# A change to a kernel

A Trainium2 kernel in raw Bass. Each change is traced through the code before it is run; then its result is given, and at the end why.

## The inputs

From the reference program:

~~~python
D_MODEL = 1024
BATCH = 1
SEQ = 512
DEPTH = 2
DEC_BATCH = 8
DEC_SEQ = 1
PAST_LEN = 4096
PAGE_SIZE = 128
N_BRANCH = 4
BR_WIDTH = D_MODEL // N_BRANCH
HEAD_DIM = 64
N_HEADS = BR_WIDTH // HEAD_DIM
RW_H = N_HEADS
RET_H = N_HEADS
GDN_H = N_HEADS
HG_H = N_HEADS
RW_LORA_W = D_MODEL // 16
RW_LORA_A = D_MODEL // 16
RW_LORA_G = D_MODEL // 8
RW_COLS = 3 * BR_WIDTH + RW_LORA_W + RW_LORA_A + RW_LORA_G
RW_GN_EPS = 64e-5
RET_COLS = 4 * BR_WIDTH
ROPE_BASE = 10000.0
GDN_CONV = 4
GDN_CONV_CH = 3 * BR_WIDTH
GDN_COLS = 4 * BR_WIDTH + 2 * GDN_H
HG_COLS = 4 * BR_WIDTH
GATE_COLS = N_BRANCH * D_MODEL
OFF_RET = RW_COLS
OFF_GDN = OFF_RET + RET_COLS
OFF_HG = OFF_GDN + GDN_COLS
OFF_GATE = OFF_HG + HG_COLS
IN_COLS = OFF_GATE + GATE_COLS
D_FF = ((8 * D_MODEL + 3 * 256 - 1) // (3 * 256)) * 256
CHUNK = 64
NORM_EPS = 1e-6
kernel_name = 'hybrid_rwkv7_retnet_gdn_hgrn2_step'
~~~

The reference program's inputs, by name, type and shape:

~~~text
x_prompt: float32 [1, 512, 1024]
x_sample: float32 [8, 1, 1024]
c_prompt: float32 [1, 1024]
c_sample: float32 [8, 1024]
state_rwkv: float32 [2, 8, 4, 64, 64]
state_rwkv_shift: float32 [2, 8, 1, 1024]
state_ret: float32 [2, 8, 4, 64, 64]
state_gdn: float32 [2, 8, 4, 64, 64]
state_gdn_conv: float32 [2, 8, 3, 768]
state_hgrn: float32 [2, 8, 4, 64, 64]
ada_w: float32 [2, 1024, 6144]
ada_b: float32 [2, 6144]
norm_mix_w: float32 [2, 1024]
w_in: float32 [2, 1024, 8200]
rw_mu: float32 [2, 1024]
rw_w0: float32 [2, 256]
rw_w2: float32 [2, 64, 256]
rw_a0: float32 [2, 256]
rw_a2: float32 [2, 64, 256]
rw_g2: float32 [2, 128, 256]
rw_k_k: float32 [2, 256]
rw_k_a: float32 [2, 256]
rw_r_k: float32 [2, 4, 64]
rw_ln_w: float32 [2, 256]
rw_ln_b: float32 [2, 256]
gdn_conv_w: float32 [2, 4, 768]
gdn_a_log: float32 [2, 4]
gdn_dt_bias: float32 [2, 4]
gdn_norm_w: float32 [2, 64]
hg_lb_logits: float32 [2, 256]
hg_norm_w: float32 [2, 256]
w_branch: float32 [2, 4, 256, 1024]
w_out: float32 [2, 1024, 1024]
norm_ffn_w: float32 [2, 1024]
w_gate_up: float32 [2, 1024, 5632]
w_down: float32 [2, 2816, 1024]
final_norm_w: float32 [1024]
~~~

## The kernel

This version passes the check below. Parts that the changes do not touch are left out, as marked.

~~~python
from contextlib import ExitStack
import numpy as np
import concourse.bass as bass
from concourse import mybir
F32 = mybir.dt.float32
F32R = mybir.dt.float32r
U8 = mybir.dt.uint8
ALU = mybir.AluOpType
ACT = mybir.ActivationFunctionType
AX_X = mybir.AxisListType.X
P128 = 128
D = 1024
KT = D // P128
SEQ, DEC = 512, 8
TT = SEQ + DEC
HALF = TT // 2
# ... lines 17 to 22 stand in the diff
NMOD = 1 + DEC
RING = 4
LEVELS = 7
NSLOT = 8
HG, RW, GD, RT = range(4)
PLACE = {RW: 0, RT: 1, GD: 2, HG: 3}
NEXP = -float(np.exp(-0.5))
def columns(*named):
    at, out = 0, {}
# ... lines 32 to 35 left out
PARAMS, NPARAM = columns(
# ... lines 37 to 46 left out
N_ADA_FIRST = 2 * KT
ADA_STEP = 4
N_COND = ADA_STEP * P128
QUARTER = P128 // 4
# ... lines 51 to 61 stand in the diff
def plan_layer():
    def gates(n):
# ... lines 64 to 77 left out
    plan = project(HG)
# ... lines 79 to 87 left out
def first_modulation():
    pairs = [(m, m + ADA_STEP) for m in range(0, N_ADA_FIRST, 2 * ADA_STEP)]
    return [(kind, m) for pair in pairs for kind in ("ada", "turn") for m in pair]
def wall_tiles():
    tiles = [("ada", m) for m in range(N_ADA_FIRST)]
    for kind, n, m in plan_layer():
        if kind == "ada":
            tiles += [("ada", m + j) for j in range(ADA_STEP)]
        if kind in ("proj", "gate"):
# ... lines 97 to 101 left out
class Count:
    def __init__(self):
        self.n = {}
    def next(self, sem):
        self.n[sem.num] = self.n.get(sem.num, 0) + 1
        return self.n[sem.num]
def build(nc, xt, wall, wbranch, wsmall, params, lora, cond, consts, masks, rope, rettab, logits, fnorm, shift,
          convst, states, y_out, pst_out, sst_out, shift_out, conv_out, xsave):
    plan = plan_layer()
    ctx = ExitStack()
    with ctx:
        def sb(name, shape, dt=F32):
            return ctx.enter_context(nc.sbuf_tensor(name, shape, dt))
# ... lines 115 to 119 left out
        def placed(name, at, shape, dt=F32):
# ... lines 121 to 126 left out
        PJ = placed("PJ", at_pj, [P128, 2, 8, TT])
# ... lines 128 to 135 left out
        X = sb("X", [P128, KT, TT])
        MG = X
# ... lines 138 to 142 left out
        GT = sb("GT", [P128, TT])
        CN = sb("CN", [P128, NCONST])
        MK = sb("MK", [P128, LEVELS + 1, P128], U8)
# ... lines 146 to 155 left out
        SHI = sb("SHI", [P128, 8, DEC])
        SHO = sb("SHO", [P128, 8, NMOD])
# ... lines 158 to 163 stand in the diff
        EM = sb("EM", [P128, 2, NC])
        EC = sb("EC", [P128, 2, NC])
# ... lines 166 to 170 left out
        WK = arena[:, 0:at_tok].rearrange("p (w t i) -> p w t i", w=NSLOT, t=2)
        TK = arena[:, at_tok:at_scores].rearrange("p (w c t i) -> p w c t i", w=3, c=NC, t=2)
# ... lines 173 to 179 stand in the diff
        TA = SCF[:, 0:1024].rearrange("p (b v) -> p b v", v=HD)
        TB = SCF[:, 1024:2048].rearrange("p (b v) -> p b v", v=HD)
        ROPE = WK[:, 5]
        RTB = WK[:, 7].rearrange("p t i -> p (t i)")[:, 0:N_RET]
# ... lines 184 to 189 stand in the diff
        dec2 = [mx[:, 2 * j:2 * j + 2, :].rearrange("p k (b v) -> p (k b) v", v=HD) for j in range(2)]
        H_parts, MG_parts, AF_parts = ({"hi": a, "lo": b} for a, b in ((H_hi, H_lo), (MG_hi, MG_lo), (AF_hi, AF_lo)))
        RK, RB, AK, MT = (SC[:, k] for k in range(4))
        GAM = AK
        def cst(name):
            a, n = CONSTS[name]
            return CN[:, a:a + n]
# ... lines 197 to 205 left out
        def chunked(x):
            return x[:, :, 0:SEQ].rearrange("p t (c i) -> p t c i", c=NC)
        def units(x, n=8):
            return x.unsqueeze(1).to_broadcast([P128, n, P128])
        def matrices(x):
            return x.rearrange("p t i -> p (t i)")[:, 0:1024].rearrange("p (u i) -> p u i", u=8)
        def halves(x, lv, late):
            return x.rearrange("p u (n h i) -> p u n h i", h=2, i=1 << lv)[:, :, :, late, :]
        def packed(x, lv):
            return x.rearrange("p u (n i) -> p u n i", i=1 << lv)
        def dec(x):
            return x[:, :, SEQ:TT]
        def di(i):
# ... lines 219 to 226 stand in the diff
        def pj(n, j):
            return PJ[:, n % 2, 2 * j:2 * j + 2, :]
# ... lines 229 to 238 left out
        gemm_done, evac = s["gemm_done"], [s["evac0"], s["evac1"]]
        gate_used, gate_ready = s["gate_used"], s["gate_ready"]
        mix_done_v, mix_done_a = s["mix_done_v"], s["mix_done_a"]
        operands_v, operands_a = s["operands_v"], s["operands_a"]
        for_scalar, for_vector = s["for_scalar"], s["for_vector"]
        vector_step, scalar_step = s["vector_step"], s["scalar_step"]
        small_loaded, state_free, state_loaded = s["small_loaded"], s["state_free"], s["state_loaded"]
# ... lines 246 to 261 left out
        top, total = WK[:, 0, 0, 8:10], WK[:, 0, 0, 24:26]
        MKF = SCF[:, 0:(LEVELS + 1) * P128].rearrange("p (l i) -> p l i", l=LEVELS + 1)
        with nc.Block() as blk:
            @blk.sync
            def _(sp):
# ... lines 267 to 271 left out
            def _(dve):
                count = Count()
                def step(ins):
                    ins.then_inc(init_step, 1)
                    dve.wait_ge(init_step, count.next(init_step))
# ... lines 277 to 284 left out
                step(dve.tensor_copy(total, LE[:, 0, :]))
                for l in range(1, DEPTH):
# ... lines 287 to 292 stand in the diff
                step(dve.memset(CS[:, :], 0.0))
                step(dve.tensor_tensor(CSK, CI, CG, ALU.mult))
                step(dve.tensor_reduce(PICK[:, :], cst("ident").rearrange("p (c n) -> p n c", c=4)[:, 0:NMOD, :], AX_X, ALU.add))
            @blk.scalar
            def _(act):
# ... lines 298 to 300 left out
                act.activation(LE, LE, ACT.Exp).then_inc(init_act, 1)
        nc.all_engine_barrier()
        with nc.Fori(0, DEPTH) as layer:
# ... lines 304 to 339 left out
            consumer, at = [-1] * N_ADA_FIRST, []
            for x, (kind, n, m) in enumerate(plan):
                if kind in ("proj", "gate"):
                    at.append(x)
                if kind in ("proj", "gate", "ada"):
                    consumer += [x] * (ADA_STEP if kind == "ada" else 1)
            mixing = len(at)
# ... lines 347 to 352 stand in the diff
                if j >= 2:
                    engine.wait_ge(*last_use[splits[j - 2][0]])
            @blk.sync
            def _(sp):
# ... lines 357 to 364 left out
                def load_tile(i):
                    if i >= RING:
                        sp.wait_ge(*last_use[i - RING])
                    sp.dma_start(ring[:, i % RING], wall_l[i]).then_inc(ring_full[i % RING], 16)
# ... lines 369 to 391 left out
            def _(pool):
                zero = cst("zero").unsqueeze(2).to_broadcast([P128, 8, P128])
                pool.wait_ge(small_loaded, 80)
                pool.tensor_tensor(wsm_hi[:, :, :], wsm[:, :, :], zero[:, :, 0:64], ALU.add).then_inc(beta_split, 1)
                pool.wait_ge(beta_split, 1)
                pool.tensor_tensor(wsm_lo[:, :, :], wsm[:, :, :], wsm_hi[:, :, :].bitcast(F32), ALU.subtract
# ... lines 398 to 403 stand in the diff
                        scalar_made += 1
                        pool.wait_ge(hi_made, scalar_made)
                    else:
                        pool.tensor_tensor(hi, ring[:, i % RING], zero, ALU.add).then_inc(pool_step, 1)
# ... lines 408 to 411 left out
            def _(pe):
                count = Count()
                used = [0, 0]
                def operands(most=FILL, sem=operands_v):
                    fill(most)
                    pe.wait_ge(sem, count.next(sem))
                def ring_tile():
                    i = used[0]
                    used[0] += 1
                    pe.wait_ge(ring_full[i % RING], 16 * (i // RING + 1))
                    return ring[:, i % RING]
                def bank():
                    g = used[1]
                    used[1] += 1
                    if g >= 2:
                        pe.wait_ge(evac[g % 2], g // 2)
# ... lines 428 to 451 left out
                def gate(n, m):
# ... lines 453 to 521 left out
                def feature_sums():
# ... lines 523 to 525 left out
                    ins.then_inc(mix_done_a, 1)
# ... lines 527 to 534 left out
                def to_tokens(j, src):
                    for t in range(2):
                        for c in range(NC):
                            ins = pe.transpose(mx[:, 2 * j + t, CH * c:CH * (c + 1)], src[:, t, CH * c:CH * (c + 1)],
                                               cst("ident"))
                    return ins
                def scores(j, cp, kk, qq):
                    for t in range(2):
                        for ci in range(2):
                            for e in range(2):
                                c = slice(CH * (2 * cp + ci), CH * (2 * cp + ci + 1))
                                r = slice(HD * e, HD * (e + 1))
                                x = CH * (2 * t + ci)
# ... lines 548 to 577 stand in the diff
                    V, K, B = TK[:, 0, c], TK[:, 1, c], TK[:, 2, c]
                    Vh = V.rearrange("p t i -> p (t i)")
                    state = ((SM, SN) if n == RW else (S, SM))[c % 2]
                    operands(FILL_CHUNK)
                    if n in (RW, GD):
# ... lines 583 to 588 left out
                        ins.then_inc(mix_done_v, 1)
# ... lines 590 to 592 left out
                        ins.then_inc(mix_done_v, 1)
                        operands(FILL_CHUNK)
                    if c % 2:
                        pe.wait_ge(operands_a, count.next(operands_a))
# ... lines 597 to 602 left out
                    ins.then_inc(mix_done_v, 1)
# ... lines 604 to 616 left out
                    ins.then_inc(mix_done_a, 1)
                    if c % 2:
                        operands(FILL_SHORT, operands_a)
                def samples(n):
# ... lines 621 to 631 left out
                    ins.then_inc(mix_done_v, 1)
                    yield
                def rms_out():
                    operands()
                    head_sums(WK[:, 1]).then_inc(mix_done_a, 1)
                    yield
                    yield
                def hgrn():
# ... lines 640 to 645 left out
                    to_tokens(1, WK[:, 3]).then_inc(mix_done_v, 1)
                    yield
                    for cp in range(2):
                        for lv in range(LEVELS + 1):
                            operands()
                            if lv == 0:
                                scores(lv % 2, cp, pj(HG, 1), pj(HG, 0)).then_inc(mix_done_v, 1)
                            else:
                                scores(lv % 2, lv % 2, WK[:, 6], WK[:, 5]).then_inc(mix_done_v, 1)
# ... lines 655 to 660 left out
                def rwkv():
# ... lines 662 to 664 left out
                    for k, t in ((0, 6), (1, 6), (2, 7)):
                        operands(FILL, operands_a)
                        over_pair(lambda tt: LO[:, k, P128 * tt:P128 * (tt + 1)],
                                  lambda tt: PJ[:, 1, t, :]).then_inc(mix_done_a, 1)
                    yield
                    operands()
                    head_sums(WK[:, 4]).then_inc(mix_done_a, 1)
                    yield
                    operands()
                    head_sums(WK[:, 4]).then_inc(mix_done_v, 1)
                    yield
                    yield
                    operands()
                    to_tokens(0, pj(RW, 2))
# ... lines 679 to 685 stand in the diff
                        scores(1, cp, WK[:, 1], WK[:, 6]).then_inc(mix_done_v, 1)
                        yield
                        operands()
# ... lines 689 to 695 stand in the diff
                    yield from samples(RW)
                    operands()
                    head_sums(WK[:, 3]).then_inc(mix_done_v, 1)
                    yield
                    operands()
                    head_sums(WK[:, 0]).then_inc(mix_done_a, 1)
                    yield
                    yield
                def gdn():
                    for _ in range(6):
                        yield
                    for _ in range(2):
                        operands()
                        head_sums(WK[:, 0]).then_inc(mix_done_a, 1)
                        yield
                    operands()
                    over_pair(lambda t: CN[0:4, CONSTS["sel"][0] + P128 * t:CONSTS["sel"][0] + P128 * (t + 1)],
                              lambda t: AB[0:4, :]).then_inc(mix_done_v, 1)
                    operands()
                    over_pair(lambda t: CN[32:36, CONSTS["sel"][0] + P128 * t:CONSTS["sel"][0] + P128 * (t + 1)],
                              lambda t: AB[32:36, :]).then_inc(mix_done_v, 1)
                    yield
                    yield
                    operands()
                    to_tokens(0, WK[:, 2])
# ... lines 721 to 728 stand in the diff
                            for e in range(2):
                                ins = pe.matmul(mx[:, e, 256 * t:256 * (t + 1)], cst(("row0", "row64")[e]),
                                                WK[:, 3, t, 256 * cp:256 * (cp + 1)], start=True, stop=True)
                        ins.then_inc(mix_done_v, 1)
                        yield
                        operands()
# ... lines 735 to 741 stand in the diff
                    yield from samples(GD)
                    yield from rms_out()
                def retention():
                    for j in range(2):
                        operands()
                        over_pair(lambda t: cst("rot"), lambda t: pj(RT, j)[:, t, :]).then_inc(mix_done_v, 1)
# ... lines 748 to 750 left out
                    to_tokens(1, WK[:, 3]).then_inc(mix_done_v, 1)
                    yield
                    for cp in range(2):
                        operands()
                        scores(0, cp, pj(RT, 1), pj(RT, 0)).then_inc(mix_done_v, 1)
# ... lines 756 to 777 left out
                for m in range(KT):
                    for _ in large(MG_parts, due=None if m else (lambda k: pe.wait_ge(x_ready, k + 1))):
# ... lines 780 to 803 left out
            def _(act):
                count = Count()
                g = [0]
                def step(ins, sem=scalar_step):
                    ins.then_inc(sem, 1)
                    act.wait_ge(sem, count.next(sem))
                def from_vector():
                    act.wait_ge(for_scalar, count.next(for_scalar))
                def products():
                    act.wait_ge(mix_done_a, count.next(mix_done_a))
                def rsqrt(out, src, scale, eps, sem=for_vector):
                    step(act.activation(out, src, ACT.Ln, scale=scale, bias=cst(eps)))
                    step(act.activation(out, out, ACT.Exp, scale=-0.5), sem)
# ... lines 817 to 822 left out
                def take_modulation(n, m):
                    src, done = large_done(N_COND)
                    act.activation(AD[n][m // ADA_STEP % 2], src[:, 0, :], ACT.Copy).then_inc(done, 1)
# ... lines 826 to 835 left out
                def round_weights():
# ... lines 837 to 840 left out
                    if j < len(splits):
                        wait_for_tile(act, j)
                        act.activation(w_hi[:, j % 2], ring[:, splits[j][0] % RING], ACT.Copy).then_inc(hi_made, 1)
                def load_states(n):
                    act.wait_ge(state_free, n + 1)
# ... lines 846 to 860 left out
                def take_chunk(c, out):
                    products()
# ... lines 863 to 875 stand in the diff
                    step(act.activation(q4(WK[:, 1]), q4(WK[:, 1]), ACT.Exp, scale=-0.5))
                    dst = pj(n, 3) if n == HG else WK[:, 2]
# ... lines 878 to 880 left out
                def hgrn():
                    load_states(HG)
                    x = pj(HG, 1)
                    act.wait_ge(evac[0], (g[0] + 1) // 2)
                    act.wait_ge(evac[1], g[0] // 2)
# ... lines 886 to 914 left out
                    yield from rms_out(HG)
                def rwkv():
# ... lines 917 to 922 stand in the diff
                    from_vector()
                    step(act.activation(PJ[0:64, 1, 6, :], PJ[0:64, 1, 6, :], ACT.Tanh))
# ... lines 925 to 944 left out
                    step(act.activation(WK[:, 6, :, p], WK[:, 6, :, p], ACT.Exp))
# ... lines 946 to 951 stand in the diff
                        yield from inverse()
# ... lines 953 to 963 left out
                def gdn():
# ... lines 965 to 967 left out
                    act.wait_ge(evac[0], (g[0] + 1) // 2)
                    act.wait_ge(evac[1], g[0] // 2)
# ... lines 970 to 992 left out
                    step(act.activation(WK[:, 5, :, p], WK[:, 3, :, p], ACT.Exp))
# ... lines 994 to 1000 stand in the diff
                        yield
# ... lines 1002 to 1031 left out
                for x, (kind, n, m) in enumerate(plan):
# ... lines 1033 to 1038 left out
                    elif kind == "proj":
                        src, done = large_done()
                        act.activation(h2(PJ[:, n % 2, m, :]), src, ACT.Copy).then_inc(done, 1)
                    elif kind == "beta":
                        src, done = large_done()
                        act.activation(h2(AB[:, :]), src[0:64], ACT.Copy).then_inc(done, 1)
# ... lines 1045 to 1073 left out
                for f in range(FT):
                    src, _ = large_done()
# ... lines 1076 to 1089 left out
            def _(dve):
                count = Count()
                g = [0]
                tt, ts, stt = dve.tensor_tensor, dve.tensor_scalar, dve.scalar_tensor_tensor
                MUL, ADD, SUB = ALU.mult, ALU.add, ALU.subtract
                p = slice(0, SEQ)
                def step(ins, sem=vector_step):
                    ins.then_inc(sem, 1)
                    dve.wait_ge(sem, count.next(sem))
                def issue(ins, sem=vector_step):
                    ins.then_inc(sem, 1)
                    count.next(sem)
                def from_scalar():
                    dve.wait_ge(for_vector, count.next(for_vector))
                def products():
                    dve.wait_ge(mix_done_v, count.next(mix_done_v))
# ... lines 1106 to 1109 left out
                def taken(ins, sem):
                    ins.then_inc(sem, 1)
                    dve.wait_ge(sem, (g[0] + 1) // 2)
                def projected(n):
                    dve.wait_ge(evac[0], (g[0] + 1) // 2)
                    dve.wait_ge(evac[1], g[0] // 2)
# ... lines 1116 to 1142 left out
                def to_end(out, src):
                    x = chunked(src)
# ... lines 1145 to 1177 stand in the diff
                            step(ts((SM, SN)[c % 2][:, t, :], S[:, t, :], EM[:, t, c:c + 1], None, MUL),
                                 (vector_step, operands_v)[t])
# ... lines 1180 to 1197 left out
                    sem = operands_v if c == 1 or (c == 0 and n != RW) or (c == 2 and n != RW) else vector_step
                    issue(stt(then[:, 0, :], now[:, 0, :], CD[:, 0, c:c + 1], ST[:, 0, :], MUL, ADD))
                    step(stt(then[:, 1, :], now[:, 1, :], CD[:, 1, c:c + 1], ST[:, 1, :], MUL, ADD),
                         sem)
# ... lines 1202 to 1307 left out
                def rwkv():
# ... lines 1309 to 1357 left out
                    step(tt(WK[:, 0, :, p], WK[:, 0, :, p], WK[:, 3, :, p], MUL), operands_v)
                    products()
# ... lines 1360 to 1367 stand in the diff
                        step(tt(RB, unit8b, units(cst("incl")), MUL), operands_v)
# ... lines 1369 to 1375 stand in the diff
                            chunk(RW, 2 * cp + ci)
                            yield
# ... lines 1378 to 1393 left out
                def gdn():
# ... lines 1395 to 1445 left out
                    take_tokens(0, 0)
# ... lines 1447 to 1455 stand in the diff
                            for t in range(2):
# ... lines 1457 to 1463 left out
                        step(tt(GAM, GAM, units(cst("incl")), MUL), operands_v)
# ... lines 1465 to 1471 stand in the diff
                            chunk(GD, 2 * cp + ci)
# ... lines 1473 to 1517 left out
                def split_sum(m):
                    from_scalar()
                    step(tt(MG_lo[:, m, :], MG[:, m, :], MG_hi[:, m, :].bitcast(F32), SUB), x_ready)
# ... lines 1521 to 1526 left out
                def add_square(k, sem=vector_step):
                    step(tt(H[:, 0, :], H[:, 0, :], H[:, k, :], ADD), sem)
# ... lines 1529 to 1547 left out
                for kind, n, m in plan:
# ... lines 1549 to 1554 left out
                    else:
                        g[0] += 1
                        dve.wait_ge(evac[(g[0] - 1) % 2], (g[0] + 1) // 2)
                        src, done = large_done()
                        if n == HG:
                            dve.wait_ge(x_saved, 16)
                            taken(tt(h2(MG[:, m, :]), src, h2(GT[:, :]), MUL), done)
# ... lines 1562 to 1570 stand in the diff
                    residual(m, 2 * KT)
                    if m:
# ... lines 1573 to 1578 left out
                def split_inner(f, sem):
                    from_scalar()
                    step(tt(AF_lo[:, f, :], AT[:, f % 2, :], AF_hi[:, f, :].bitcast(F32), SUB), sem)
# ... lines 1582 to 1594 left out
        with nc.Block() as blk:
            @blk.vector
            def _(dve):
# ... lines 1598 to 1610 left out
            def _(pe):
# ... lines 1612 to 1617 left out
            def _(act):
# ... lines 1619 to 1625 left out
            def _(sp):
# ... lines 1627 to 1667 left out
    for lv in range(LEVELS):
# ... lines 1669 to 1684 left out
def kernel(**inputs):
# ... lines 1686 to 1708 left out
    for i, (kind, m) in enumerate(wall_tiles()):
# ... lines 1710 to 1720 left out
    def put(name, x):
        at, n = PARAMS[name]
# ... lines 1723 to 1749 left out
        args.append(nc.dram_tensor(name, x.shape, mybir.dt.from_np(x.dtype), kind="ExternalInput").ap())
# ... lines 1751 to 1753 left out
        args.append(nc.dram_tensor(name, shape, F32, kind="ExternalOutput").ap())
# ... lines 1755 to 1766 left out
~~~

## The check

Each version is built for the chip and then run in the instruction-level simulator with its race detector on. The run must end, and the outputs must be finite and agree with the reference within bounds. A version can fail by a data race, a semaphore race, a deadlock, NaN or inf, wrong values, a read of memory that it has not written, or a refusal by the build. The simulator fills memory that was never written with NaN and refuses most reads of bytes that still belong to an earlier tile. The race detector takes semaphore waits and drains, with what follows from them, as order. Queue order serves between TensorE's matmuls and transposes, except in the row-tile case below; on another engine it does not order a compute instruction's write after an earlier compute instruction's read, whatever the distance. It also counts as data races, when nothing orders them, two engines on one PSUM bank and 32-partition quadrant, reads included; two matmuls from different row tiles of one tiling mode into one bank and quadrant; and two Pool instructions in which different Q7 cores both read or both write the same 16 partitions, the cores being counted from each operand's start partition. A wait on an engine's compute instruction covers its earlier compute instructions. Most reads of SBUF or PSUM bytes last written under another tensor's name are refused, padding included.

## Change 1, to the kernel above

~~~diff
--- before.py
+++ after.py
@@ -17,6 +17,8 @@
 DEPTH = 2
 HD = 64
 CH = 128
+BLK = 32
+SBLK = BLK // 2
 NC = SEQ // CH
 D_FF = 2816
 FT = D_FF // P128
@@ -51,11 +53,12 @@
 FILL, FILL_SHORT, FILL_CHUNK = 30, 0, 8
 PARTS = (("lo", "hi"), ("hi", "lo"), ("hi", "hi"))
 PARTS_BESIDE = {HG: 4, RW: 2, GD: 0, RT: 2}
-BEFORE = {HG: [12, 8, 8, 8, 8], RW: [7, 11, 7, 12, 10, 10, 8, 8],
-          GD: [4, 4, 4, 4, 4, 6, 4, 4, 10, 8, 8, 4],
+DIAGONAL = 5
+BEFORE = {HG: [12, 8, 8, 8, 8], RW: [7, 11, 7, 12, 10, 10, 8, 8] + [5] * DIAGONAL,
+          GD: [4, 4, 4, 4, 4, 6, 4, 4, 10, 8, 8, 4] + [5] * DIAGONAL,
           RT: [8, 4, 8]}
-PAIR = {HG: [4] * (LEVELS + 1) + [4, 4], RW: [3, 3] + [1] * LEVELS + [4, 4],
-        GD: [4, 4] + [1] * LEVELS + [4, 4], RT: [3, 3, 3]}
+PAIR = {HG: [4] * (LEVELS + 1) + [4, 4], RW: [3, 3, 3, 3, 4, 4],
+        GD: [4, 4, 3, 3, 4, 4], RT: [3, 3, 3]}
 AFTER = {HG: [8, 4, 4, 4], RW: [8, 4, 4, 4, 4], GD: [8, 4, 4, 4], RT: [8, 4, 4, 4]}
 IDLE = {n: BEFORE[n] + 2 * PAIR[n] + AFTER[n] for n in range(4)}
 STAGES = {n: len(x) for n, x in IDLE.items()}
@@ -158,6 +161,7 @@
         CVI = sb("CVI", [P128, 6, 3, DEC])
         CVO = sb("CVO", [P128, 6, 3, NMOD])
         mark = sb("mark", [4, 1])
+        HALVES = sb("HALVES", [P128, 2])
         NA = sb("NA", [4, 1])
         GC = sb("GC", [P128, 2, NC, 2])
         CD = sb("CD", [P128, 2, NC])
@@ -173,7 +177,8 @@
         SCF = arena[:, at_scores:at_scores + 4096]
         SC = SCF.rearrange("p (k u i) -> p k u i", k=4, u=8)
         GRF = arena[:, at_scores + 4096:at_scores + 6144]
-        M = GRF[:, 0:1024].rearrange("p (u i) -> p u i", u=8)
+        TOP = GRF[:, 0:512].rearrange("p (u i) -> p u i", u=8)
+        PRODUCT = GRF[:, 512:1024].rearrange("p (u i) -> p u i", u=8)
         LT = GRF[:, 1024:2048].rearrange("p (u i) -> p u i", u=8)
         SD = GRF[:, 0:1024].rearrange("p (b v) -> p b v", v=HD)
         RHS, U, ST = GRF[:, 1024:1280], GRF[:, 1280:1536], GRF[:, 1536:1792].rearrange("p (t i) -> p t i", t=2)
@@ -184,6 +189,7 @@
         mx = ctx.enter_context(nc.psum_tensor("mx", [P128, 4, 512], F32))
         gm = ctx.enter_context(nc.psum_tensor("gm", [P128, 2, 2, 512], F32))
         quad = mx[:, :, 0:HALF]
+        flat = mx.rearrange("p b x -> p (b x)")
         unit8 = mx[:, 0:2, :].rearrange("p e (x i) -> p (e x) i", x=4)
         unit8b = mx[:, 2:4, :].rearrange("p e (x i) -> p (e x) i", x=4)
         tok4 = [mx[:, 2 * j:2 * j + 2, :].rearrange("p t (c i) -> p t c i", c=NC) for j in range(2)]
@@ -219,8 +225,11 @@
             return DI[:, i, :].rearrange("p (t b) -> p t b", t=2)
         def dib(i):
             return DI[:, i, :].unsqueeze(2).to_broadcast([P128, 16, HD])
-        W = matrices(WK[:, 7])
-        L_LEVEL = {RW: (matrices(WK[:, 5]), matrices(PJ[:, 1, 6:8, :])), GD: (matrices(WK[:, 4]), matrices(WK[:, 2]))}
+        INV, INVT = (WK[:, 7].rearrange("p t i -> p (t i)")[:, a:a + 512].rearrange("p (u i) -> p u i", i=BLK)
+                     for a in (0, 512))
+        COLUMNS = {n: WK[:, w].rearrange("p t i -> p (t i)") for n, w in ((RW, 5), (GD, 4))}
+        DECAY = WK[:, 2].rearrange("p t i -> p (t i)")[:, 0:512].rearrange("p (u i) -> p u i", i=BLK)
+        ROWS, COLS = SCF[:, 0:1024], SCF[:, 1024:2048]
         AD = {n: [room[:, j, 0:N_COND] for j in range(2)] for n, room in
               ((HG, WK[:, 7]), (RW, PJ[:, 1, 0:2]), (GD, PJ[:, 0, 4:6]), (RT, WK[:, 4]))}
         i64b = cst("i64").unsqueeze(1).to_broadcast([P128, 16, HD])
@@ -287,6 +296,9 @@
                     step(dve.tensor_tensor(total, total, LE[:, l, :], ALU.add))
                 step(dve.reciprocal(total, total))
                 step(dve.memset(LB[:, 0, :], 0.0))
+                step(dve.tensor_reduce(WK[:, 3, 0, 0:8].rearrange("p (h q) -> p q h", h=2),
+                                       cst("ident").rearrange("p (q h x) -> p q h x", h=2, x=SBLK), AX_X, ALU.add))
+                step(dve.tensor_reduce(HALVES[:, :], WK[:, 3, 0, 0:8].rearrange("p (h q) -> p h q", h=2), AX_X, ALU.add))
                 for l in range(1, DEPTH):
                     step(dve.tensor_tensor(LE[:, l, :], LE[:, l, :], total, ALU.mult))
                     step(dve.tensor_tensor(LB[:, l, :], LB[:, l - 1, :], LE[:, l, :], ALU.add))
@@ -347,6 +359,11 @@
             on_scalar = {j for j, (i, _) in enumerate(splits)
                          if j >= mixing + 2 or (j >= 2 and consumer[i - RING] <= at[j - 2])}
             rounds_after = {at[j - 2]: j in on_scalar for j in range(2, mixing + 2)}
+            products, pool_sums = len(first_modulation()), {}
+            for x, (kind, n, m) in enumerate(plan):
+                products += 2 if kind == "gate" else kind != "mix"
+                if kind == "gate" and n in (RW, GD):
+                    pool_sums[at.index(x)] = (m, products)
             def wait_for_tile(engine, j):
                 i = splits[j][0]
                 engine.wait_ge(ring_full[i % RING], 16 * (i // RING + 1))
@@ -398,6 +415,11 @@
                                    ).then_inc(beta_split, 1)
                 scalar_made = 0
                 for j, (i, _) in enumerate(splits):
+                    for jx in range(max(0, j - 2), j):
+                        if jx in pool_sums and (jx == j - 2 or i - RING < len(consumer) and consumer[i - RING] > at[jx]):
+                            m, product = pool_sums.pop(jx)
+                            pool.wait_ge(evac[(product - 1) % 2], (product + 1) // 2)
+                            pool.tensor_tensor(MG[:, m, :], MG[:, m, :], GT[:, :], ALU.add).then_inc(gate_used, 1)
                     wait_for_tile(pool, j)
                     hi = w_hi[:, j % 2]
                     if j in on_scalar:
@@ -548,30 +570,46 @@
                                 ins = pe.matmul(mx[:, 2 * j + e, x:x + CH], kk[r, t, c], qq[r, t, c],
                                                 start=True, stop=True)
                     return ins
-                def inverse(n):
-                    operands()
+                def diagonal_scores(kk, qq):
+                    for t in range(2):
+                        for c in range(NC):
+                            for b in range(CH // BLK):
+                                for e in range(2):
+                                    s = slice(CH * c + BLK * b, CH * c + BLK * (b + 1))
+                                    r = slice(HD * e, HD * (e + 1))
+                                    x = 1280 + BLK * ((2 * e + t) * NC + c)
+                                    ins = pe.matmul(flat[BLK * b:BLK * (b + 1), x:x + BLK], kk[r, t, s], qq[r, t, s],
+                                                    start=True, stop=True)
+                    return ins
+                def inverse(cp):
+                    def blocks():
+                        for u in range(8):
+                            for a in (0, 2 * BLK):
+                                yield u, u // 2 * NC + 2 * cp + u % 2, slice(a, a + BLK), slice(a + BLK, a + 2 * BLK)
+                    operands(FILL_SHORT)
+                    for u, m, i, j in blocks():
+                        ins = pe.matmul(mx[j, 0, BLK * u:BLK * (u + 1)], LT[i, u, j], INV[i, m, :], start=True, stop=True)
+                    ins.then_inc(mix_done_a, 1)
+                    operands(FILL_SHORT, operands_a)
+                    for u, m, i, j in blocks():
+                        ins = pe.matmul(mx[i, 1, BLK * u:BLK * (u + 1)], PRODUCT[j, u, 0:BLK], INVT[j, m, :],
+                                        start=True, stop=True)
+                        if i.start == 0:
+                            ins = pe.matmul(mx[j, 2, BLK * u:BLK * (u + 1)], INVT[j, m, :], PRODUCT[j, u, 0:BLK],
+                                            start=True, stop=True)
+                    ins.then_inc(mix_done_v, 1)
+                    yield
+                    top, low = slice(0, 2 * BLK), slice(2 * BLK, 4 * BLK)
+                    operands(FILL_SHORT)
                     for u in range(8):
-                        ins = pe.transpose(mx[:, u // 4, CH * (u % 4):CH * (u % 4 + 1)], L_LEVEL[n][0][:, u, :], cst("ident"))
+                        ins = pe.matmul(mx[low, 3, HD * u:HD * (u + 1)], LT[top, u, low], TOP[top, u, :], start=True, stop=True)
+                    ins.then_inc(mix_done_a, 1)
+                    operands(FILL_SHORT, operands_a)
+                    for u in range(8):
+                        ins = pe.matmul(mx[top, 0, HD * u:HD * (u + 1)], PRODUCT[low, u, :], MT[low, u, low],
+                                        start=True, stop=True)
                     ins.then_inc(mix_done_v, 1)
                     yield
-                    for lv in range(1, LEVELS):
-                        l = L_LEVEL[n][lv % 2]
-                        for g in range(2):
-                            operands(FILL_SHORT)
-                            for u in range(4 * g, 4 * g + 4):
-                                ins = pe.matmul(mx[:, g, CH * (u % 4):CH * (u % 4 + 1)], l[:, u, :], M[:, u, :],
-                                                start=True, stop=True)
-                            ins.then_inc(mix_done_a, 1)
-                        for g in range(2):
-                            operands(FILL_SHORT, operands_a)
-                            for h, (a, b) in enumerate(((W, MT), (MT, W))[:1 if lv == LEVELS - 1 else 2]):
-                                for u in range(4 * g, 4 * g + 4):
-                                    x = 256 * h + 64 * (u % 4)
-                                    ins = pe.matmul(mx[:, 2 + g, x:x + 64].rearrange("p (n i) -> p n i", i=1 << lv),
-                                                    a[:, u, :], halves(b[:, u:u + 1, :], lv, 1 - h)[:, 0],
-                                                    start=True, stop=True)
-                            ins.then_inc(mix_done_v, 1)
-                        yield
                 def chunk(n, c, qin, ain):
                     cs = slice(CH * c, CH * (c + 1))
                     heads = [(t, e, (e * 2 + t) * 2 + c % 2, HD * (2 * t + e)) for t in range(2) for e in range(2)]
@@ -679,7 +717,10 @@
                     to_tokens(1, pj(RW, 1)).then_inc(mix_done_v, 1)
                     operands()
                     to_tokens(0, WK[:, 1]).then_inc(mix_done_v, 1)
-                    yield
+                    diagonal_scores(WK[:, 1], WK[:, 0]).then_inc(mix_done_v, 1)
+                    yield
+                    for _ in range(DIAGONAL):
+                        yield
                     for cp in range(2):
                         operands()
                         scores(0, cp, pj(RW, 1), WK[:, 6])
@@ -689,7 +730,7 @@
                         scores(0, cp, pj(RW, 1), WK[:, 0])
                         scores(1, cp, WK[:, 1], WK[:, 0]).then_inc(mix_done_v, 1)
                         yield
-                        yield from inverse(RW)
+                        yield from inverse(cp)
                         for ci in range(2):
                             chunk(RW, 2 * cp + ci, WK[:, 6], WK[:, 0])
                             yield
@@ -721,8 +762,22 @@
                     to_tokens(1, WK[:, 4]).then_inc(mix_done_v, 1)
                     yield
                     operands()
-                    to_tokens(0, WK[:, 3]).then_inc(mix_done_v, 1)
-                    yield
+                    for t in range(2):
+                        for c in range(NC):
+                            x = 2 * (t * NC + c)
+                            ins = pe.matmul(mx[:, 0, x:x + 2], WK[:, 3, t, CH * c:CH * (c + 1)],
+                                            cst("ident")[:, 0:P128:HD], start=True, stop=True)
+                    ins.then_inc(mix_done_v, 1)
+                    for t in range(2):
+                        for e in range(2):
+                            for b in range(CH // BLK):
+                                s = slice(BLK * b, BLK * (b + 1))
+                                pe.matmul(mx[s, 1, CH * (2 * e + t):CH * (2 * e + t + 1)], cst(("row0", "row64")[e])[:, s],
+                                          chunked(WK[:, 3])[:, t, :, s], start=True, stop=True)
+                    diagonal_scores(pj(GD, 1), WK[:, 1]).then_inc(mix_done_v, 1)
+                    yield
+                    for _ in range(DIAGONAL):
+                        yield
                     for cp in range(2):
                         operands()
                         for t in range(2):
@@ -735,7 +790,7 @@
                         scores(0, cp, pj(GD, 1), pj(GD, 0))
                         scores(1, cp, pj(GD, 1), WK[:, 1]).then_inc(mix_done_v, 1)
                         yield
-                        yield from inverse(GD)
+                        yield from inverse(cp)
                         for ci in range(2):
                             chunk(GD, 2 * cp + ci, WK[:, 6], WK[:, 5])
                             yield
@@ -863,13 +918,17 @@
                     step(act.activation(out[:, :, CH * c:CH * (c + 1)],
                                         mx[:, 2, 0:256].rearrange("p (t i) -> p t i", t=2), ACT.Copy), operands_a)
                 def inverse():
-                    yield
-                    for _ in range(1, LEVELS):
-                        for g in range(2):
-                            products()
-                            step(act.activation(W[:, 4 * g:4 * g + 4, :], mx[:, g, :].rearrange("p (u i) -> p u i", u=4),
-                                                ACT.Copy), operands_a)
-                        yield
+                    products()
+                    for a, sem in ((BLK, scalar_step), (3 * BLK, operands_a)):
+                        r = slice(a, a + BLK)
+                        step(act.activation(PRODUCT[r, :, 0:BLK], mx[r, 0, 0:8 * BLK].rearrange("p (u i) -> p u i", u=8),
+                                            ACT.Copy), sem)
+                    yield
+                    products()
+                    r = slice(2 * BLK, 4 * BLK)
+                    step(act.activation(PRODUCT[r, :, :], mx[r, 3, :].rearrange("p (u i) -> p u i", u=8), ACT.Copy),
+                         operands_a)
+                    yield
                 def rms_out(n):
                     products()
                     step(act.activation(q4(WK[:, 1]), quad, ACT.Ln, scale=1.0 / HD, bias=cst("eps")))
@@ -917,6 +976,7 @@
                     act.wait_ge(rows_ready, 1)
                     act.dma_start(of_layer(shift_out).rearrange("l p k n -> (l p) k n"), SHO[:, :, :]
                                   ).then_inc(rows_stored, 16)
+                    step(act.activation(MT, units(cst("zero").to_broadcast([P128, P128])), ACT.Copy))
                     yield
                     yield
                     yield
@@ -946,6 +1006,8 @@
                     step(act.activation(WK[:, 0, :, p], WK[:, 0, :, p], ACT.Exp), for_vector)
                     yield
                     yield
+                    for _ in range(DIAGONAL):
+                        yield
                     for cp in range(2):
                         yield
                         yield
@@ -994,7 +1056,11 @@
                     step(act.activation(WK[:, 4, :, p], WK[:, 4, :, p], ACT.Exp), for_vector)
                     yield
                     yield
-                    yield
+                    from_vector()
+                    step(act.activation(DECAY, DECAY, ACT.Exp), for_vector)
+                    yield
+                    for _ in range(DIAGONAL):
+                        yield
                     for cp in range(2):
                         from_vector()
                         step(act.activation(GAM, GAM, ACT.Exp), for_vector)
@@ -1145,33 +1211,76 @@
                     return tt(chunked(out), x[:, :, :, CH - 1:CH].to_broadcast([P128, 2, NC, CH]), x, SUB)
                 def take_tokens(which, j, sem=vector_step):
                     step(dve.tensor_copy(TK[:, which].rearrange("p c t i -> p t c i"), tok4[j]), sem)
+                def diagonal_inverse(n, blocks, sem):
+                    def doubled(x):
+                        return x[:, 0:1056].rearrange("p (n x) -> p n x", n=2)
+                    def square(x, a, i):
+                        return x[:, 0:a * i * i].rearrange("p (n j k) -> p n j k", n=a, k=i)
+                    l = ROWS.rearrange("p (i j) -> p i j", j=BLK)
+                    cols = doubled(SCF[:, 1024:])[:, :, 0:SBLK * BLK].rearrange("p n (j k) -> p n j k", k=BLK)
+                    wide = COLUMNS[n]
+                    picked = wide[:, 0:2 * 272].rearrange("p (n x) -> p n x", n=2)[:, :, 0:256].rearrange(
+                        "p n (j k) -> p n j k", k=BLK)[:, :, :, 0:SBLK]
+                    c = wide[:, 0:512].rearrange("p (f j i) -> p f j i", f=2, i=BLK)
+                    part = wide[:, 768:1024].rearrange("p (n j k) -> p n j k", n=2, k=SBLK)
+                    issue(dve.memset(COLS, 0.0))
+                    issue(dve.memset(c[:, 1, :, 0:SBLK], 0.0))
+                    step(dve.transpose(ROWS, blocks.rearrange("p u i -> p i u").unsqueeze(2).to_broadcast(
+                        [P128, BLK, 2, 4 * NC])), sem)
+                    step(dve.memset(COLS[:, 0:1024:BLK + 1], 1.0))
+                    for i in range(1, SBLK):
+                        if i in (9, 13):
+                            yield
+                        t = square(GRF, 2, i)
+                        step(tt(t, doubled(SCF[:, BLK * i:])[:, :, 0:i].unsqueeze(2).to_broadcast([P128, 2, i, i]),
+                                cols[:, :, 0:i, 0:i], MUL))
+                        step(dve.tensor_reduce(cols[:, :, 0:i, i], t, AX_X, ADD, negate=True))
+                    for f in range(2):
+                        (issue, step)[f](ts(part[:, f], cols[:, f, SBLK // 2:, 0:SBLK], HALVES[:, 1:2], None, MUL))
+                    for f in range(2):
+                        (issue, step)[f](stt(picked[:, f], cols[:, f, 0:SBLK // 2, 0:SBLK], HALVES[:, 0:1], part[:, f], MUL, ADD))
+                    yield
+                    t = GRF.rearrange("p (i j k) -> p i j k", i=SBLK, k=SBLK)
+                    y = wide[:, 768:896].rearrange("p (j i) -> p j i", i=SBLK)
+                    step(tt(t, l[:, SBLK:, 0:SBLK].unsqueeze(2).to_broadcast([P128, SBLK, SBLK // 2, SBLK]),
+                            c[:, 0, :, 0:SBLK].unsqueeze(1).to_broadcast([P128, SBLK, SBLK // 2, SBLK]), MUL))
+                    step(dve.tensor_reduce(y.rearrange("p j i -> p i j"), t, AX_X, ADD))
+                    yield
+                    step(tt(t, cols[:, 1, :, 0:SBLK].rearrange("p k i -> p i k").unsqueeze(2).to_broadcast(
+                        [P128, SBLK, SBLK // 2, SBLK]), y.unsqueeze(1).to_broadcast([P128, SBLK, SBLK // 2, SBLK]), MUL))
+                    step(dve.tensor_reduce(c[:, 0, :, SBLK:].rearrange("p j i -> p i j"), t, AX_X, ADD, negate=True))
+                    for f in range(2):
+                        step(dve.transpose(INV[:, :, SBLK * f:SBLK * (f + 1)].rearrange("p u (h j) -> p j h u", h=2),
+                                           c[:, f]))
+                    issue(dve.memset(TOP[0:BLK, :, BLK:], 0.0))
+                    step(dve.transpose(INVT, INV))
+                    yield
                 def inverse(n, cp):
-                    l = L_LEVEL[n]
-                    step(tt(l[0], LT, units(MK[:, 0, :]), MUL), operands_v)
-                    issue(tt(MT, units(cst("ident")), l[0], SUB))
-                    step(tt(l[1], LT, units(MK[:, 1, :]), MUL))
-                    products()
-                    for g in range(2):
-                        u = slice(4 * g, 4 * g + 4)
-                        step(tt(M[:, u, :], units(cst("ident"), 4), unit8[:, u, :], SUB), operands_v)
-                    yield
-                    for lv in range(1, LEVELS):
-                        if lv < LEVELS - 1:
-                            step(tt(l[(lv + 1) % 2], LT, units(MK[:, lv + 1, :]), MUL))
-                        for g in range(2):
-                            products()
-                            u = slice(4 * g, 4 * g + 4)
-                            x, y = (packed(mx[:, 2 + g, 256 * h:256 * (h + 1)].rearrange("p (u i) -> p u i", u=4), lv)
-                                    for h in range(2))
-                            m, mt = halves(M[:, u, :], lv, 0), halves(MT[:, u, :], lv, 1)
-                            if lv < LEVELS - 1:
-                                issue(tt(mt, mt, x, SUB))
-                                step(tt(m, m, y, SUB), operands_v)
-                            else:
-                                step(tt(mt, mt, x, SUB), operands_v if n == GD and g else vector_step)
-                                if g and cp:
-                                    step(dve.memset(mark[:, :], 0.0), state_free)
-                        yield
+                    def of_pair(x, r):
+                        return x[r].rearrange("p (g c) i -> p g c i", c=NC)[:, :, 2 * cp:2 * cp + 2, :]
+                    def by_unit(x, r, i):
+                        return x[r, :, i].rearrange("p (g c) i -> p g c i", c=2)
+                    for b in range(CH // BLK):
+                        r = slice(BLK * b, BLK * (b + 1))
+                        issue(dve.tensor_copy(by_unit(MT, r, r), of_pair(INVT, r)))
+                        if b < 2:
+                            issue(dve.tensor_copy(by_unit(TOP, r, r), of_pair(INV, r)))
+                    products()
+                    for a in (0, 2 * BLK):
+                        r = slice(a, a + BLK)
+                        issue(ts(MT[r, :, a + BLK:a + 2 * BLK], mx[r, 1, 0:8 * BLK].rearrange("p (u i) -> p u i", u=8),
+                                 -1.0, None, MUL))
+                    r = slice(BLK, 2 * BLK)
+                    step(ts(TOP[r, :, 0:BLK], mx[r, 2, 0:8 * BLK].rearrange("p (u i) -> p u i", u=8), -1.0, None, MUL),
+                         operands_v)
+                    yield
+                    products()
+                    top, low = slice(0, 2 * BLK), slice(2 * BLK, 4 * BLK)
+                    step(ts(MT[top, :, low], mx[top, 0, :].rearrange("p (u i) -> p u i", u=8), -1.0, None, MUL),
+                         operands_v if n == GD else vector_step)
+                    if cp:
+                        step(dve.memset(mark[:, :], 0.0), state_free)
+                    yield
                 def chunk(n, c):
                     if n == RW:
                         for t in range(2):
@@ -1360,8 +1469,10 @@
                     take_tokens(0, 0)
                     take_tokens(1, 1, operands_v)
                     products()
-                    take_tokens(2, 0, operands_v)
-                    yield
+                    take_tokens(2, 0)
+                    yield
+                    products()
+                    yield from diagonal_inverse(RW, flat[:, 1280:1792].rearrange("p (u i) -> p u i", i=BLK), operands_v)
                     for cp in range(2):
                         products()
                         issue(tt(RK, unit8, units(cst("incl")), MUL))
@@ -1369,7 +1480,7 @@
                         yield
                         products()
                         issue(tt(AK, unit8, units(cst("strict")), MUL))
-                        step(dve.tensor_copy(LT, unit8b))
+                        step(dve.tensor_copy(LT, unit8b), operands_v)
                         yield
                         yield from inverse(RW, cp)
                         for ci in range(2):
@@ -1447,9 +1558,17 @@
                     take_tokens(2, 1, operands_v)
                     yield
                     products()
-                    cols = mx[:, 0:2, :].rearrange("p t (c e x) -> p t c e x", c=NC, e=2)[:, :, :, :, 0]
-                    step(dve.tensor_copy(GC[:, :, :, :], cols), operands_v)
-                    yield
+                    step(dve.tensor_copy(GC.rearrange("p t c e -> p (t c e)"), mx[:, 0, 0:4 * NC]))
+                    products()
+                    by_block = lambda x: x.rearrange("p (e y) i -> p e y i", e=2)
+                    rows, heads = (flat[:, x:x + 512].rearrange("p (u i) -> p u i", i=BLK) for x in (512, 1280))
+                    step(tt(by_block(DECAY), by_block(rows), GC.rearrange("p t c e -> p e (t c)").unsqueeze(3).to_broadcast(
+                        [P128, 2, 2 * NC, BLK]), SUB))
+                    step(ts(DECAY, DECAY, 0.0, None, ALU.min), for_scalar)
+                    from_scalar()
+                    step(tt(DECAY, heads, DECAY, MUL), operands_v)
+                    yield
+                    yield from diagonal_inverse(GD, DECAY, vector_step)
                     for cp in range(2):
                         products()
                         for e in range(2):
@@ -1465,7 +1584,7 @@
                         yield
                         products()
                         issue(tt(RB, unit8, GAM, MUL))
-                        step(tt(LT, unit8b, GAM, MUL))
+                        step(tt(LT, unit8b, GAM, MUL), operands_v)
                         yield
                         yield from inverse(GD, cp)
                         for ci in range(2):
@@ -1562,9 +1681,12 @@
                             step(dve.tensor_copy(NA[:, :], NA[:, :]), gate_used)
                         else:
                             taken(tt(h2(GT[:, :]), src, h2(GT[:, :]), MUL), done)
-                            step(tt(MG[:, m, :], MG[:, m, :], GT[:, :], ADD), gate_used)
-                            if n == RT and m:
-                                split_sum(m - 1)
+                            if n == RT:
+                                if m == 0:
+                                    dve.wait_ge(gate_used, 3 * KT)
+                                step(tt(MG[:, m, :], MG[:, m, :], GT[:, :], ADD), gate_used)
+                                if m:
+                                    split_sum(m - 1)
                 split_sum(KT - 1)
                 for m in range(KT):
                     dve.wait_ge(x_loaded[m // 2], 16)
~~~

### Trace

1. Hunks in order.
- `BLK = 32`, `SBLK = 16`, `DIAGONAL = 5`; new stage lists for RW and GD.
- New tensor `HALVES`; `M` replaced by `TOP`, `PRODUCT` in `GRF`; view `flat` of `mx` (512 columns a bank).
- `INV`, `INVT` in `WK[:, 7]`; `COLUMNS`, `DECAY`, `ROWS`, `COLS`.
- Two init reduces fill `HALVES`.
- `pool_sums`: the `MG += GT` of RW and GD moves to Pool (`evac`, `gate_used`).
- PE: `diagonal_scores` (`flat` 1280..1791), new `inverse(cp)` on banks 0 to 3, new GD matmuls into banks 0 and 1.
- ACT: new `inverse`, zeroing of `MT`, Exp of `DECAY`.
- DVE: `diagonal_inverse`, new `inverse`, `operands_v` increments moved, wait `gate_used >= 3 * KT`.

2. Do the stage counts agree? GD: `BEFORE` grows from 12 to 17 and `PAIR` is 6. PE, DVE and ACT each add 5 yields (`diagonal_inverse` yields at i = 9, i = 13 and three more times), and every `inverse` yields twice: 2 + 2 + 2 chunks = 6. RW: PE and ACT add 5. DVE has `take_tokens(2, 0)`, a yield, then 5. The counts match.

3. Do the handshakes balance? RW: PE increments `mix_done_v` for `to_tokens(0, WK[:, 1])` and for `diagonal_scores`; DVE calls `products()` twice. The `operands_v` dropped from `take_tokens(2, 0)` returns on `dve.transpose(ROWS, ...)`, which also releases banks 2 and 3. In each `inverse`, PE waits twice on `operands_v` (the `LT` step, then the `TOP` step) and twice on `operands_a`. ACT gives two `operands_a` and takes two `mix_done_a`; DVE takes two `mix_done_v`. The removed level loop took its waits away on all three engines together.

4. Banks and row tiles of `diagonal_scores`. `x = 1280 + 32 * ((2e + t) * 4 + c)`. For e = 0, x runs 1280..1535, bank 2. For e = 1 it runs 1536..1791, bank 3. `r` starts at partition 64e, so each row tile has its own bank. In RW the DVE meanwhile reads `tok4[0]`, banks 0 and 1, and its read of banks 2 and 3 ended at `take_tokens(1, 1, operands_v)`, which PE awaited. In GD the DVE copy of `mx[:, 0, 0:16]` runs beside PE writes to banks 1, 2 and 3 only.

5. Row tiles in PE `inverse`. `blocks()` gives (i, j) = (0:32, 32:64) and (64:96, 96:128).
- Phase 1: row tile 0 writes bank 0 quadrant 1; row tile 64 writes bank 0 quadrant 3.
- Phase 2: row tile 32 writes bank 1 quadrant 0 and bank 2 quadrant 1; row tile 96 writes bank 1 quadrant 2.
- Phase 3: row tile 0 into bank 3, partitions 64:128. Phase 4: row tile 64 into bank 0, partitions 0:64.
- Earlier writers of the same bank and quadrant are separated by `operands(...)` waits, each following from a PE increment. No pair of row tiles shares a bank and quadrant unordered.

6. Is `MT` written before its first read? ACT zeroes it at the start of RW; the blocks below the diagonal are not written again by `diagonal_inverse`, since `ROWS` and `COLS` are `SCF[0:2048]` and `MT` is `SCF[3072:4096]`. `cols` reaches `SCF[1024 + 528 + 511]` = 2063 in its view, but the indices used (k ≤ 15) stop at 1552 + 15·32 + 15 = 2047. In GD, `GAM` is `AK`, not `MT`. Whether the zeroing is ordered against HG or RT uses of `SC` lies in left-out lines.

7. Are the DVE copies at the head of `inverse` ordered after PE's reads of `MT`? For cp = 1 they follow `products()` on the scores, which PE issued after the chunks of cp = 0, so that wait covers them. PE reads `TOP` and `MT` after the `TOP` step's `operands_v`, which covers the issued copies. `TOP[0:32, :, 32:]` is set by the issued memset; `step(dve.transpose(INVT, INV))` covers it, and the previous `step` covers the read of `t` in `GRF`.

8. Does ACT's write of `PRODUCT` (`GRF[512:1024]`) race the DVE's `t`? ACT's `products()` follows PE's `operands(FILL_SHORT)` on the `LT` step, which comes after the whole of `diagonal_inverse`. ACT reads bank 0 after the DVE's read of `unit8` by the same chain.

9. Writes after reads inside `diagonal_inverse`.
- `COLS` memset, then the diagonal memset: the transpose `step` lies between.
- GD: the issued memsets touch `SCF` and `WK[:, 4]`; PE's transposes of `WK[:, 4]` ended two `products()` earlier. `DECAY` overwrites `WK[:, 2]` after the same waits.
- `picked` f = 1 starts at 272 = row 0, column 16 of `c[:, 1]`, disjoint from the zeroed columns 0:16; `c[:, 0, :, 16:]` is written by the last reduce. All of `c` is defined.
- `y` reuses `part` after the `stt` step. `t` is always rewritten after a stepped reduce.
- `HALVES`: p = 32q + 16h + x, so the reduces give the half h of each partition, matching matrix u = p mod 32 = 16h + m.

10. Operand legality. All new DVE ops with two SBUF inputs start at partition 0; copies have source and destination on the same `r`. `tt(DECAY, heads, DECAY)` has one PSUM input. Matmul operands share their start partition. Patterns stay at three free dimensions. `dve.transpose` with a broadcast, strided PSUM source: the Trainium skill does not say. The Pool add uses SBUF only, with all operands starting at partition 0.

11. Pool sums. For gate at position x, `products` counts two per gate, so the wait is `evac[(product - 1) % 2] >= (product + 1) // 2` on the DVE's `taken(tt(GT, src, GT))`. That orders Pool's read of `GT`. Pool then increments `gate_used` once per gate, as the DVE did, and the ACT wait on `gate_used` before rewriting `GT` is left out. Can Pool's write of `MG[:, m]` pass the previous writer? The gate product implies ACT's `gate_used` wait, hence the earlier sums. Could `gate_used` increments from Pool and DVE interleave? Each increment follows a product that follows the previous increment, and RT starts with `dve.wait_ge(gate_used, 3 * KT)` = 24 = HG, RW and GD gates.

12. Can the placement deadlock? The sum for jx is emitted at j = jx + 2 at the latest, before `wait_for_tile(pool, j)`. It needs the PE product of tile jx, which needs split jx, already done. It is pulled to j = jx + 1 when the ring slot waits on a later consumer. A stall of split jx + 1 behind it only delays PE. Whether `evac` can run past the waited value unordered depends on `bank()` and on left-out counts; the DVE's passing waits use the same form of count.

13. `INV` and `INVT` occupy `WK[:, 7]` through both pairs, where `W` lay; `AD[HG]` and `RTB` belong to other mixers. GD's `AD` is `PJ[:, 0, 4:6]`, untouched. Growth is 8 bytes a partition.

14. Weighing. No printed line gives an unordered pair, an unbalanced count or an unwritten read. The riskiest new accesses are Pool's `MG += GT`, closed by `pool.wait_ge(evac[...])` and `dve.wait_ge(gate_used, 3 * KT)`, and the shared banks of `inverse`, closed by distinct quadrants. Residual risk lies in the builder's treatment of the new transposes and in the ordering of the `MT` zeroing. The forecast is a pass, with moderate confidence.

Verdict before the run: it passes the check (chance of passing: 57 in 100).

### Result

The version passed the check. It also gave the right result on a Trainium2 chip.

## Why change 1 passed

A near version failed with a data race:

~~~text
PsumBankConflict: PSUM bank conflict (core 0): PE WRITE(mx) and the earlier PE WRITE(mx) both use PSUM bank 2, partitions 0-31, and nothing orders them: the earlier instruction is PE instruction #1570 and engine PE is only synchronized with PE instructions through #1532. PSUM collision: two Tensor Engine matmuls from different row tiles (stationary operands at SBUF partitions 0 and 64, tiling mode 64x32) write the same PSUM bank quadrant (partitions 0-31 and 0-31) without ordering. The PE array runs different row tiles of one tiling mode concurrently; on trn2 this is NRT error 1004 (PSUM_COLLISION) at 4 or more fp32 columns per matmul and silently wrong sums at 1-2 columns.
[cut]
~~~

From that version to this one (the hunks that bear on the fault; 3 others are left out):

~~~diff
--- before.py
+++ after.py
@@ -190,4 +190,5 @@
         gm = ctx.enter_context(nc.psum_tensor("gm", [P128, 2, 2, 512], F32))
         quad = mx[:, :, 0:HALF]
+        flat = mx.rearrange("p b x -> p (b x)")
         unit8 = mx[:, 0:2, :].rearrange("p e (x i) -> p (e x) i", x=4)
         unit8b = mx[:, 2:4, :].rearrange("p e (x i) -> p (e x) i", x=4)
@@ -570,5 +571,5 @@
                                                 start=True, stop=True)
                     return ins
-                def diagonal_scores(bank, kk, qq):
+                def diagonal_scores(kk, qq):
                     for t in range(2):
                         for c in range(NC):
@@ -577,6 +578,6 @@
                                     s = slice(CH * c + BLK * b, CH * c + BLK * (b + 1))
                                     r = slice(HD * e, HD * (e + 1))
-                                    x = BLK * ((2 * e + t) * NC + c)
-                                    ins = pe.matmul(mx[BLK * b:BLK * (b + 1), bank, x:x + BLK], kk[r, t, s], qq[r, t, s],
+                                    x = 1280 + BLK * ((2 * e + t) * NC + c)
+                                    ins = pe.matmul(flat[BLK * b:BLK * (b + 1), x:x + BLK], kk[r, t, s], qq[r, t, s],
                                                     start=True, stop=True)
                     return ins
@@ -717,5 +718,5 @@
                     operands()
                     to_tokens(0, WK[:, 1]).then_inc(mix_done_v, 1)
-                    diagonal_scores(2, WK[:, 1], WK[:, 0]).then_inc(mix_done_v, 1)
+                    diagonal_scores(WK[:, 1], WK[:, 0]).then_inc(mix_done_v, 1)
                     yield
                     for _ in range(DIAGONAL):
~~~

The exposed place is `diagonal_scores`. Its innermost loop alternates `e`, and `r = slice(HD * e, HD * (e + 1))` puts the stationary operand `kk[r, t, s]` at SBUF partition 0 or 64. These are two row tiles issued back to back with no wait, both writing partitions `BLK * b` onward. The rule comes from the check, the message and the Trainium skill's page "PSUM — Partial Sum Buffer", which agree: different row tiles of one tiling mode must not write one bank and quadrant unordered, and queue order does not serve.

The near version used `x = BLK * ((2 * e + t) * NC + c)` inside one `bank`, so e = 0 took columns 0..255 and e = 1 took 256..511 of the same bank. The message names bank 2, partitions 0-31, operands at partitions 0 and 64, mode 64x32. That fits `diagonal_scores(2, WK[:, 1], WK[:, 0])` at b = 0, so the pair is likely its first two matmuls.

The passing line `x = 1280 + BLK * (...)` into `flat` straddles the bank boundary at 1536: e = 0 writes 1280..1535 (bank 2) and e = 1 writes 1536..1791 (bank 3). GD calls the same function; its call in the near version is not printed. In the passing version its row matmuls write bank 1, clear of both banks.

The trace in hindsight. Step 4 decided it: 1280..1535 in bank 2 for e = 0, 1536..1791 in bank 3 for e = 1, one bank per row tile. The pass settles, for the check, the doubts left open: the builder accepts the broadcast PSUM-source `dve.transpose` (step 10), the `MT` zeroing is ordered (step 6), and the Pool sums neither deadlock nor race on `evac` and `gate_used` (steps 11, 12). The chip run gave the right result as well. Steps 6, 11 and 12 rested on left-out lines; step 11's claim that each gate product implies ACT's `gate_used` wait, and its count of 24 increments, were inferred, not printed.

To carry over. When a loop of matmuls alternates the start partition of its stationary operand with no wait between, compute the PSUM bank and quadrant of each output; disjoint columns of one bank do not separate row tiles.
